# A change to a kernel

A Trainium2 kernel in Tile. Each change is traced through the code before it is run; then its result is given, and at the end why.

## The inputs

From the reference program:

~~~python
D_MODEL = 1024
BATCH = 1
SEQ = 1024
DEPTH = 2
DEC_BATCH = 1
DEC_SEQ = 64
PAST_LEN = 512
CHUNK = 64
N_MIXERS = 2
N_ATTN_LAYERS = (DEPTH + 1) // 2
N_SSM_LAYERS = DEPTH // 2
N_HEADS = 16
N_KV_HEADS = 4
HEAD_DIM = D_MODEL // N_HEADS
Q_PER_KV = N_HEADS // N_KV_HEADS
QKV_DIM = (N_HEADS + 2 * N_KV_HEADS) * HEAD_DIM
ROT_DIM = HEAD_DIM // 4
ROPE_THETA = 500000.0
WINDOW = 128
BAND_CHUNKS = WINDOW // CHUNK
GROUP_SIZE = 16
N_GROUPS = D_MODEL // GROUP_SIZE
STATE_DIM = 64
D_FF = 2816
CONV_WIDTH = 3
NORM_EPS = 1e-6
NEG_INF = -1e30
kernel_name = 'swa_sink_s5_convffn_stream_step'
_drawn_inputs = setup_inputs
def setup_inputs(seed: int = 0) -> dict:
    key = jax.random.key(seed)
    ks = iter(jax.random.split(key, 40))
    f32 = jnp.float32
    def nrm(shape, scale=1.0):
        return jax.random.normal(next(ks), shape, f32) * scale
    na, ns = N_ATTN_LAYERS, N_SSM_LAYERS
    win_rows = min(WINDOW, PAST_LEN)
    lam_im = jnp.pi * jnp.arange(STATE_DIM, dtype=f32)[None, None, :] + nrm((ns, N_GROUPS, STATE_DIM), 0.01)
    return {
        'x_prompt': nrm((BATCH, SEQ, D_MODEL)),
        'x_sample': nrm((DEC_BATCH, DEC_SEQ, D_MODEL)),
        'cache_k': nrm((na, DEC_BATCH, win_rows, N_KV_HEADS, HEAD_DIM)),
        'cache_v': nrm((na, DEC_BATCH, win_rows, N_KV_HEADS, HEAD_DIM)),
        'state_ssm_re': nrm((ns, DEC_BATCH, N_GROUPS, STATE_DIM), 0.5),
        'state_ssm_im': nrm((ns, DEC_BATCH, N_GROUPS, STATE_DIM), 0.5),
        'cache_conv': nrm((DEPTH, DEC_BATCH, CONV_WIDTH - 1, 2 * D_FF)),
        'g_pre_mix': 1.0 + nrm((DEPTH, D_MODEL), 0.05),
        'g_post_mix': 1.0 + nrm((DEPTH, D_MODEL), 0.05),
        'g_pre_ffn': 1.0 + nrm((DEPTH, D_MODEL), 0.05),
        'g_post_ffn': 1.0 + nrm((DEPTH, D_MODEL), 0.05),
        'w_qkv': nrm((na, D_MODEL, QKV_DIM), D_MODEL ** -0.5),
        'b_qkv': nrm((na, QKV_DIM), 0.02),
        'attn_sinks': nrm((na, N_HEADS), 0.5),
        'w_o': nrm((na, D_MODEL, D_MODEL), D_MODEL ** -0.5),
        'b_o': nrm((na, D_MODEL), 0.02),
        'ssm_lam_re': -0.5 + nrm((ns, N_GROUPS, STATE_DIM), 0.01),
        'ssm_lam_im': lam_im,
        'ssm_log_dt': jax.random.uniform(next(ks), (ns, N_GROUPS), f32, math.log(1e-3), math.log(1e-1)),
        'ssm_b_re': nrm((ns, N_GROUPS, STATE_DIM, GROUP_SIZE), (2 * GROUP_SIZE) ** -0.5),
        'ssm_b_im': nrm((ns, N_GROUPS, STATE_DIM, GROUP_SIZE), (2 * GROUP_SIZE) ** -0.5),
        'ssm_c_re': nrm((ns, N_GROUPS, GROUP_SIZE, STATE_DIM), (2 * STATE_DIM) ** -0.5),
        'ssm_c_im': nrm((ns, N_GROUPS, GROUP_SIZE, STATE_DIM), (2 * STATE_DIM) ** -0.5),
        'ssm_d': nrm((ns, D_MODEL)),
        'w_glu': nrm((ns, D_MODEL, 2 * D_MODEL), D_MODEL ** -0.5),
        'b_glu': nrm((ns, 2 * D_MODEL), 0.02),
        'w_up': nrm((DEPTH, D_MODEL, 2 * D_FF), D_MODEL ** -0.5),
        'conv_w': nrm((DEPTH, CONV_WIDTH, 2 * D_FF), CONV_WIDTH ** -0.5),
        'conv_b': nrm((DEPTH, 2 * D_FF), 0.02),
        'w_down': nrm((DEPTH, D_FF, D_MODEL), D_FF ** -0.5),
    }
def setup_inputs(seed=0):
    import zlib
    import numpy as np
    out = dict(_drawn_inputs(seed))
    spreads = {}
    factors = {'attn_sinks': 8.0, 'ssm_lam_re': 15.91, 'b_glu': 3.101}
    for name, (base, spread) in spreads.items():
        noise = np.random.default_rng([zlib.crc32(name.encode()), seed]).standard_normal(out[name].shape)
        drawn = base * np.exp(spread * noise) if base else spread * noise
        out[name] = jnp.asarray(drawn.astype(out[name].dtype))
    for name, factor in factors.items():
        out[name] = (out[name] * factor).astype(out[name].dtype)
    return out
~~~

## The kernel

This version passes the check below. Parts that the changes do not touch are left out, as marked.

~~~python
import math
from contextlib import ExitStack, contextmanager
import concourse.bass as bass
import concourse.tile as tile
from concourse import mybir
from concourse._compat import with_exitstack
F32 = mybir.dt.float32
F32R = mybir.dt.float32r
I32 = mybir.dt.int32
AF = mybir.ActivationFunctionType
ALU = mybir.AluOpType
AX = mybir.AxisListType
P = 128
D = 1024
KD = 8
SEQ, DEC, PAST = 1024, 64, 512
T = SEQ + DEC
BLK = [(0, 384), (384, 384), (768, 320)]
DFF = 2816
KF = DFF // P
MAGIC = 0x5F3759DF
AHEAD = 2
LOW = 1500
NC_ = 137
OBC, OCC, OTB = 128, 256, 384
PRM = 660
HALVES = ((slice(0, 64), slice(64, 128)), (slice(64, 128), slice(0, 64)))
class Core:
    def __init__(self, ctx, tc, a):
        self.ctx, self.tc, self.nc, self.a = ctx, tc, tc.nc, a
        nc = self.nc
        pool = lambda n, **k: ctx.enter_context(tc.tile_pool(name=n, bufs=1, **k))
        self.ready, self.wsrc = [], [("w_qk", 8), ("w_qk", 9), ("w_v", 0), ("w_v", 1)] + [("w_qk", m) for m in range(KD)]
        self.wsrc += [("w_o", m) for m in range(KD)]
        for i in range(2):
            for c in range(KF // 2 + 1):
                if c < KF // 2:
                    self.wsrc += [("w_up", i, m + e) for m in (2 * c, 2 * c + 1) for e in (0, KF)]
                if c > 0:
                    self.wsrc += [("w_down", i, 2 * c - 2 + e) for e in range(2)]
            if i == 0:
                self.wsrc.append(None)
                self.wsrc += [("w_glu", m + e) for m in range(KD) for e in (0, KD)]
        self.const = pool("const")
        self.wts = pool("wts")
        self.blk = pool("blk")
        self.yp = pool("yp")
        self.tmp = pool("tmp")
        self.small = pool("small")
        self.ps = pool("ps", space=bass.MemoryType.PSUM)
        self.dram = pool("dr", space=bass.MemoryType.DRAM)
        jp = self.col_minus_row()
        self.ident = self.const.tile([P, P], F32, name="ident")
        nc.vector.tensor_scalar(self.ident, jp, 0.0, None, op0=ALU.is_equal)
        self.ones = self.const.tile([P, 1], F32, name="ones")
        nc.vector.memset(self.ones, 1.0 / D)
        self.eps = self.const.tile([P, 1], F32, name="eps")
        nc.vector.memset(self.eps, 1e-6)
        pp = a["pp"]
        self.pp = self.const.tile([P, pp.shape[1]], F32, name="ppt")
        nc.gpsimd.dma_start(self.pp, pp)
        self.nsnk = self.const.tile([P, 8], F32, name="nsnk")
        nc.vector.tensor_scalar(self.nsnk, self.pp[:, PPO["snk"]:PPO["snk"] + 8], -1.0, None, op0=ALU.mult)
    def col_minus_row(self):
        jp = self.t4([P, P], "jp", I32)
        self.nc.gpsimd.iota(jp, pattern=[[1, P]], base=0, channel_multiplier=-1)
        return jp
    def bt(self, pool, b, name, dt=F32):
        n = BLK[b][1]
        if b < 2:
            return pool.tile([P, KD, n], dt, name=name, tag=pool.name + "A", bufs=4 if pool is self.blk else 2)
        return pool.tile([P, KD, n], dt, name=name, tag=pool.name + "B", bufs=2 if pool is self.blk else 1)
    def t4(self, shape, name, dt=F32):
        return self.tmp.tile(shape, dt, name=name, tag="t4", bufs=5)
    def big(self, shape, name, dt=F32R):
        return self.wts.tile(shape, dt, name=name, tag="big", bufs=6)
    @contextmanager
    def later(self, n):
        p = self.tc.cur_priority
        self.tc.cur_priority = p + n
        yield
        self.tc.cur_priority = p
    @contextmanager
    def boundary(self):
        with self.tc.tile_pool(name="bd", bufs=1) as self.bd:
            yield
    def n2(self, n, name):
        return self.bd.tile([P, 2, n], F32, name=name, bufs=2)
    def pt(self, shape, name):
        return self.prep.tile(shape, F32, name=name, tag="pt", bufs=2)
    def mm_ps(self, name="mm"):
        return self.ps.tile([P, 512], F32, name=name, tag="mm", bufs=6)
    def sm_ps(self, name="sm"):
        return self.ps.tile([P, 512], F32, name=name, tag="sm", bufs=2)
    @staticmethod
    def staged(units, lag=1):
        live = []
        for u in units + [None] * 8:
            if u is not None:
                live.append(u)
            for v in list(reversed(live)):
                if next(v, StopIteration) is StopIteration:
                    live.remove(v)
    @staticmethod
    def tail_order(n, k):
        return [(m, b) for m in range(n - k) for b in range(3)] + [(m, b) for b in range(3) for m in range(n - k, n)]
    def unit(self, src):
        self.load_ahead(1 + AHEAD)
        x, w = self.ready.pop(0)
        assert x is src or x == src, "order of use"
        return w
    def load_ahead(self, n):
        while len(self.wsrc) and len(self.ready) < n and self.wsrc[0] is not None:
            x = self.wsrc.pop(0)
            self.ready.append((x, self.load_unit(x)))
    def load_unit(self, src):
        nc = self.nc
        ap = self.a[src[0]]
        for i in src[1:]:
            ap = ap[i]
        raw = self.wts.tile([P, D], F32, name="raw", bufs=2)
        nc.sync.dma_start(raw, ap)
        w = self.big([P, 2, D], "whl")
        nc.scalar.activation(w[:, 0], raw, AF.Copy)
        nc.vector.tensor_sub(w[:, 1], raw, w[:, 0].bitcast(F32))
        return w
    def mm3(self, out, w, sl, xh, xl, start, stop):
        nc = self.nc
        nc.tensor.matmul(out, w[:, 0, sl], xl, start=start, stop=False)
        nc.tensor.matmul(out, w[:, 0, sl], xh, start=False, stop=False)
        nc.tensor.matmul(out, w[:, 1, sl], xh, start=False, stop=stop)
    def rstd(self, src, n, tag, root, extra=False, bcast=True):
        nc = self.nc
        acc = self.n2(n, tag)
        nc.scalar.activation(acc, src[:, 0:2], AF.Square)
        for q in range(1, 4):
            sq = self.n2(n, tag)
            nc.scalar.activation(sq, src[:, 2 * q:2 * q + 2], AF.Square)
            nc.vector.tensor_add(acc, acc, sq)
        nc.vector.tensor_add(acc[:, 0], acc[:, 0], acc[:, 1])
        cuts = [(c, min(c + P, n)) for c in range(0, n, P)] + ([(n - P, n)] if extra else [])
        pr = self.sm_ps("pr")
        st = pr[:, 384:]
        for i, (c, e) in enumerate(cuts):
            nc.tensor.matmul(st[:e - c, i:i + 1], acc[:, 0, c:e], self.ones, start=True, stop=True)
        nt = len(cuts)
        v = self.small.tile([P, 4, 4], F32, name="nv" + tag, bufs=1 if tag == "sqa" else 3)
        x, hx, r, t = (v[:, i, :nt] for i in range(4))
        if root:
            k, w = n // P, n % P
            parts = [(slice(0, P), slice(0, k))]
            if w:
                nc.vector.memset(v, 1.0)
                parts += [(slice(0, w), slice(k, k + 1))] + ([(slice(0, P), slice(k + 1, nt))] if extra else [])
            for p, c in parts:
                nc.scalar.activation(x[p, c], st[:, :nt][p, c], AF.Sqrt, bias=self.eps[p])
                nc.vector.tensor_scalar(hx[p, c], st[:, :nt][p, c], 1e-6, -0.5, op0=ALU.add, op1=ALU.mult)
            nc.vector.reciprocal(r, x)
            self.refine(r, t, hx)
        else:
            self.inv_root(n, extra, nt, st, v, x, hx, r, t)
        for i, (c, e) in enumerate(cuts[:(n + P - 1) // P] if bcast else []):
            w = e - c
            nc.tensor.transpose(pr[:, c:e], r[:w, i:i + 1].to_broadcast([w, P]), self.ident[:w, :w])
        return pr, r
    def refine(self, r, t, hx):
        nc = self.nc
        nc.vector.tensor_mul(t, r, r)
        nc.vector.tensor_mul(t, t, hx)
        nc.vector.scalar_tensor_tensor(r, t, 1.5, r, op0=ALU.add, op1=ALU.mult)
    def inv_root(self, n, extra, nt, st, v, x, hx, r, t):
# ... lines 172 to 185 left out
        for _ in range(3):
            self.refine(r, t, hx)
    def pre_norm(self, xt, b, g, rb, root=True, extra=False):
        nc = self.nc
        t0, n = BLK[b]
        hh, hl = self.bt(self.blk, b, "hh", F32R), self.bt(self.blk, b, "hl", F32R)
        for k in range(KD):
            gk = g[:, k:k + 1]
            nc.scalar.activation(hh[:, k], xt[:, k], AF.Copy, scale=gk)
            nc.vector.scalar_tensor_tensor(hl[:, k], xt[:, k], gk, hh[:, k].bitcast(F32), op0=ALU.mult, op1=ALU.subtract)
        pr, r = self.rstd(xt, n, "sqb", root, extra)
        nc.scalar.activation(rb[:, t0:t0 + n], pr[:, :n], AF.Copy)
        return hh, hl, r
    def post_norm(self, y, b, g, xsrc, root, roomy):
        nc = self.nc
        n = BLK[b][1]
        xs = []
        for q in range(0, 4, 2) if roomy else range(4):
            w = 4 if roomy else 2
            xl = self.big([P, w, n], "xl", F32) if roomy else self.n2(n, "xl")
            nc.sync.dma_start(xl, xsrc[:, 2 * q:2 * q + w])
            xs += [xl[:, i:i + 2] for i in range(0, w, 2)]
        pr, _ = self.rstd(y, n, "sqa", root)
        for q in range(4):
            for k in range(2 * q, 2 * q + 2):
                nc.vector.scalar_tensor_tensor(y[:, k], y[:, k], g[:, k:k + 1], pr[:, :n], op0=ALU.mult, op1=ALU.mult)
            (nc.vector if q % 2 else nc.gpsimd).tensor_add(y[:, 2 * q:2 * q + 2], y[:, 2 * q:2 * q + 2], xs[q])
    def ffn(self, i, h, rb, after, side=None):
        nc, tc, a = self.nc, self.tc, self.a
        off = PPO
        cw = lambda j, m: self.pp[:, off["cw"] + (i * 3 + j) * 44 + m:off["cw"] + (i * 3 + j) * 44 + m + 1]
        cb = lambda m: self.pp[:, off["cb"] + i * 44 + m:off["cb"] + i * 44 + m + 1]
        y = [None] * 3
        cst = self.small.tile([P, 44, 2, 2], F32, name="cst", bufs=1)
        def up_start(m):
            w = self.unit(("w_up", i, m))
            u = self.t4([P, T + 4], "u")
            nc.vector.memset(u[:, 0:2], 0.0)
            c0 = off["cc"] + (i * 44 + m) * 2
            nc.vector.tensor_copy(u[:, SEQ + 2:SEQ + 4], self.pp[:, c0:c0 + 2])
            return w, u
        def up_block(w, u, b):
            t0, n = BLK[b]
            ps = self.mm_ps()
            for k in range(KD):
                self.mm3(ps[:, :n], w, slice(k * P, (k + 1) * P), h[b][0][:, k], h[b][1][:, k], k == 0, k == KD - 1)
            np_ = min(n, SEQ - t0)
            nc.vector.tensor_mul(u[:, t0 + 2:t0 + 2 + np_], rb[:, t0:t0 + np_], ps[:, :np_])
            if np_ < n:
                nc.vector.tensor_mul(u[:, SEQ + 4:], rb[:, SEQ:], ps[:, np_:n])
        def up_tile(m):
            if m in first:
# ... lines 238 to 242 left out
            nc.vector.tensor_copy(cst[:, m], bass.AP(tensor=u.tensor, offset=u[:, SEQ:SEQ + 2].offset,
                                                     ap=[u.ap[0], [T + 2 - SEQ, 2], [1, 2]]))
            t = self.t4([P, T + 2], "t")
            nc.scalar.activation(t, u[:, 0:T + 2], AF.Identity, bias=cb(m), scale=cw(0, m))
            nc.vector.scalar_tensor_tensor(t, u[:, 1:T + 3], cw(1, m), t, op0=ALU.mult, op1=ALU.add)
            nc.vector.scalar_tensor_tensor(t, u[:, 2:T + 4], cw(2, m), t, op0=ALU.mult, op1=ALU.add)
            return t
        def g_tile(f):
            ta = up_tile(f)
            nc.scalar.activation(ta, ta, AF.Gelu_apprx_tanh)
            tb = up_tile(KF + f)
            nc.vector.tensor_mul(ta[:, :SEQ], ta[:, :SEQ], tb[:, :SEQ])
            nc.vector.tensor_mul(ta[:, SEQ + 2:], ta[:, SEQ + 2:], tb[:, SEQ + 2:])
            gp = self.big([P, 2, T], "g")
            for s, d, n in ((0, 0, SEQ), (SEQ + 2, SEQ, DEC)):
                nc.scalar.activation(gp[:, 0, d:d + n], ta[:, s:s + n], AF.Copy)
                nc.vector.tensor_sub(gp[:, 1, d:d + n], ta[:, s:s + n], gp[:, 0, d:d + n].bitcast(F32))
            return gp
        def down(c, gs, last):
            ws = [self.unit(("w_down", i, 2 * c + k)) for k in range(2)]
            def part(b):
                t0, n = BLK[b]
                if c == 0:
                    y[b] = self.bt(self.yp, b, "y")
# ... lines 267 to 284 left out
        for c in range(KF // 2):
            gs = []
            f_ = 2 * c
            for k in range(2):
                gs.append(g_tile(2 * c + k))
                for _ in range(1 if f_ + k < 3 else 2):
                    if side is not None:
                        with self.later(LOW):
                            next(side, None)
            if prev is not None:
                down(c - 1, prev, False)
            prev = gs
        nc.gpsimd.dma_start(a["o_conv"][i], cst.rearrange("p m s j -> p (m s j)"))
        if side is not None:
            for _ in side:
                pass
            self.pms = [self.ssm_pm(q) for q in range(2)]
        with self.boundary():
            down(KF // 2 - 1, prev, True)
    def attention(self, h, rb, after):
        nc, tc, a = self.nc, self.tc, self.a
        off = PPO
        with tc.tile_pool(name="at", bufs=1) as ap:
            kT = ap.tile([P, 2, T + P], F32, name="kT")
            vt = ap.tile([P, 10, 2 * P], F32, name="vt")
            cs = self.big([P, 2, T], "cs", F32)
            bv = self.t4([P, 2 * P], "bv")
            nc.gpsimd.dma_start(cs, a["rope"])
            nc.gpsimd.dma_start(bv, a["b_v"].to_broadcast([P, 2 * P]))
            nc.gpsimd.dma_start(kT[:, :, T:], a["cache_k"])
            nc.gpsimd.dma_start(vt[:, 9], a["cache_v"])
            swap = [i + 8 if i < 8 else i - 8 if i < 16 else i for i in range(32)]
            q = [None] * 3
            def rope_tile(m, dst):
                w = self.unit(("w_qk", m))
                for b, (t0, n) in enumerate(BLK):
                    ps = self.mm_ps()
                    for k in range(KD):
                        self.mm3(ps[:, :n], w, slice(k * P, (k + 1) * P), h[b][0][:, k], h[b][1][:, k], k == 0, k == KD - 1)
                    x = self.t4([P, 2, n], "rx")
                    bc = off["bqkv"] + m
                    nc.vector.tensor_mul(x[:, 0], rb[:, t0:t0 + n], ps[:, :n])
                    nc.scalar.activation(x[:, 0], x[:, 0], AF.Identity, bias=self.pp[:, bc:bc + 1])
                    nc.vector.stream_shuffle(x[:, 1], x[:, 0], swap)
# ... lines 329 to 331 left out
            for p in range(2):
                rope_tile(8 + p, lambda b: kT[:, p, BLK[b][0]:BLK[b][0] + BLK[b][1]])
            wv = [self.unit(("w_v", i)) for i in range(2)]
            for tt in range(9):
                b = min(tt // 3, 2)
                o = tt * P - BLK[b][0] if tt < 8 else BLK[2][1] - P
                ps = self.mm_ps()
                for k in range(KD):
# ... lines 340 to 355 left out
            for m in range(8):
                rope_tile(m, lambda b: q[b][:, m])
            oh = [None] * 3
            def scores(c, p):
                b = min(c // 6, 2)
                t0 = c * 64 - BLK[b][0]
                odd = c == 16 or c % 2 == 1
                nk = 64 * min(c + 1, 3) if c < 16 else 192
# ... lines 364 to 370 left out
                first = 1 if c < 2 else 0
                qb = self.t4([P, 4, 2, 64], "qb")
                nc.gpsimd.memset(qb[:64, :, 1], 0.0)
                nc.gpsimd.memset(qb[64:, :, 0], 0.0)
# ... lines 375 to 386 left out
                s4 = self.small.tile([P, 5, 4], F32, name="s4", bufs=3)
                mx, nm, sm, es, rr = (s4[:, i] for i in range(5))
                sps = []
                for jj in range(2):
# ... lines 391 to 394 left out
                    nc.vector.tensor_reduce(mx[:, 2 * jj:2 * jj + 2], ps, axis=AX.X, op=ALU.max)
                    sps.append(ps)
                snk = self.pp[:, off["snk"] + p * 4:off["snk"] + p * 4 + 4]
                nc.vector.scalar_tensor_tensor(nm, mx, -0.125, self.nsnk[:, p * 4:p * 4 + 4], op0=ALU.mult, op1=ALU.min)
# ... lines 399 to 406 left out
                pv = pt[:, :, e0:e0 + nk // 64].rearrange("q j e k -> q j (e k)")
                nc.vector.tensor_mul(pv, pv, rr[:, :, None].to_broadcast([P, 4, nk]))
                for i in range(first, 2):
                    ps = self.mm_ps("tps")
# ... lines 411 to 419 left out
                for e in range(2):
                    for i in range(first, 2):
                        nc.tensor.matmul(po[64 * e:64 * e + 64, :256],
                                         vt[:, tiles[i], (2 * p + e) * 64:(2 * p + e) * 64 + 64],
                                         tT[:, i].rearrange("k (j a q) -> k a j q", j=4, a=2)[:, e], start=i == first, stop=i == 1)
                if oh[b] is None:
                    oh[b] = self.bt(self.blk, b, "oh", F32R), self.bt(self.blk, b, "ol", F32R)
                oo = [x[:, p * 4:p * 4 + 4, t0:t0 + 64] for x in oh[b]]
# ... lines 428 to 432 left out
        ws = {}
        with self.boundary():
            for m, b in self.tail_order(KD, 5):
                t0, n = BLK[b]
                if m not in ws:
                    ws[m] = self.unit(("w_o", m))
                w = ws[m]
# ... lines 440 to 447 left out
    def ssm_setup(self):
        nc, a = self.nc, self.a
        NG = 64
        self.prm = self.dram.tile([P, NG, PRM], F32, name="prm")
        self.kd = self.dram.tile([NG * 32, 15, 16], F32, name="kd")
        self.sd = self.dram.tile([P, NG, 2, 16], F32, name="sd")
        self.cf = self.const.tile([P, 5, NG], F32, name="cf")
        self.sg = self.const.tile([P, 2], F32, name="sg")
        nc.vector.memset(self.sg[:64, 0:1], -1.0)
        nc.vector.memset(self.sg[64:, 0:1], 1.0)
        nc.vector.memset(self.sg[:64, 1:2], 1.0)
        nc.vector.memset(self.sg[64:, 1:2], -1.0)
    def ssm_small(self):
        nc, a = self.nc, self.a
        V = nc.vector
        NG = 64
        ta = self.prep.tile([P, 4, 2, 138], F32, name="tab").rearrange("p a b c -> p (a b c)")[:, :12 * NG].rearrange("p (a g) -> p a g", a=12)
        tb = self.prep.tile([P, 4, P], F32, name="t2").rearrange("p a b -> p (a b)")[:, :4 * NG].rearrange("p (a g) -> p a g", a=4)
        pw = [self.pt([P, NG, 16], f"pw{i}") for i in range(2)]
        nc.sync.dma_start(ta[:, 0:3], a["s_lam"])
        lr, li = ta[:, 0], ta[:, 1]
        T1, T2, T3, T4_ = (tb[:, i] for i in range(4))
        ts = lambda o, i, s1, o1, s2=None, o2=None: V.tensor_scalar(o, i, s1, s2, op0=o1, **({"op1": o2} if o2 is not None else {}))
        MUL, ADD, SUB = ALU.mult, ALU.add, ALU.subtract
        def exp(out, x):
            big = 12582912.0 + 127.0
            ts(T1, x, 1.4426950408889634, MUL, big, ADD)
            ts(T2, T1, big, SUB)
            V.scalar_tensor_tensor(T3, T2, -0.693145751953125, x, op0=MUL, op1=ADD)
            V.scalar_tensor_tensor(T3, T2, -1.42860677e-6, T3, op0=MUL, op1=ADD)
            V.tensor_scalar(T1.bitcast(I32), T1.bitcast(I32), 23, None, op0=ALU.logical_shift_left)
            ts(T2, T3, 1.0 / 40320, MUL)
            for k in range(7, 0, -1):
                V.scalar_tensor_tensor(T2, T2, 1.0 / math.factorial(k), T3, op0=ADD, op1=MUL)
            V.scalar_tensor_tensor(out, T2, 1.0, T1, op0=ADD, op1=MUL)
# ... lines 483 to 525 left out
        for o, x, y, op in ((crb, lr, li, ADD), (ci, li, lr, SUB)):
            u, v = (nr, pi[:, :, 1]) if op is ADD else (pi[:, :, 1], nr)
            V.tensor_mul(T1, u, lr)
            V.tensor_mul(T2, v, li)
# ... lines 530 to 550 left out
        for i in range(2):
            nc.sync.dma_start(self.sd[:, :, i], pw[i])
    def ssm_chunk(self, q):
        nc, a = self.nc, self.a
        G, V = nc.gpsimd, nc.vector
        g0 = 4 * q
        gs = slice(g0, g0 + 4)
        if q == 0:
            z = self.pt([P, 8, 112], "z0")
            G.memset(z, 0.0)
            for e in range(2):
                nc.sync.dma_start(self.kd[e * D:e * D + D, 0:7].rearrange("(b p) t i -> p b (t i)", p=P), z)
        bc = self.prep.tile([P, 4, 144], F32, name="bc", bufs=1)
        pw = self.prep.tile([P, 4, 2, 16], F32, name="pw")
        nc.sync.dma_start(pw, self.sd[:, gs])
        nc.sync.dma_start(bc[:, :, 0:80], a["s_bc"][:, gs])
        bs, bw, ca, cb = (bc[:, :, 16 * i:16 * i + 16] for i in range(4))
        bb, b2, nb = bc[:, :, 80:112], bc[:, :, 112:128], bc[:, :, 128:144]
        t1 = self.pt([P, 2, 4, P], "t1")
        tmp = t1[:, 0]
        t2 = self.prep.tile([P, 4, P], F32, name="t2")
        cf = lambda i: self.cf[:, i, gs, None].to_broadcast([P, 4, 16])
        nc.vector.memset(bb[:, :, 16:], 0.0)
        nc.vector.tensor_mul(bb[:, :, :16], bs, cf(0))
# ... lines 575 to 580 left out
        nc.vector.tensor_scalar(nb, cb, -1.0, None, op0=ALU.mult)
        row = lambda x: x[:, :, :, None].to_broadcast([P, 4, 16, 8])
        pwr = lambda i, k: pw[:, :, i, None, k:k + 8].to_broadcast([P, 4, 16, 8])
        pp = self.pt([P, 4, P], "pp")
        v4 = lambda x: x.rearrange("p g (i t) -> p g i t", i=16)
        V.tensor_mul(v4(pp), row(ca), pwr(0, 1))
        V.tensor_mul(v4(tmp), row(nb), pwr(1, 1))
        V.tensor_add(pp, pp, tmp)
        nc.sync.dma_start(self.prm[:, gs, OCC:OCC + P], pp)
        kps = self.sm_ps("kps")
        for e in range(4):
# ... lines 592 to 594 left out
        kt = self.prep.tile([P, P + 16], F32, name="kt")
# ... lines 596 to 600 left out
        nc.vector.tensor_add(kt[:, 0:16], dm, kps[:, 0:16])
        nc.sync.dma_start(self.kd[g0 * 32:g0 * 32 + P, 7:].rearrange("j t i -> j (t i)"), kt[:, 0:P])
        w = t1[:, 1]
        for s in range(8):
            ws = v4(w)[:, :, :, s]
            pk = lambda i: pw[:, :, i, 7 - s:8 - s].to_broadcast([P, 4, 16])
            V.tensor_mul(ws, bb[:, :, :16], pk(0))
            V.tensor_mul(v4(tmp)[:, :, :, s], b2, pk(1))
        V.tensor_add(w, w, tmp)
        wps = self.sm_ps("wps")
        for e in range(4):
            nc.tensor.transpose(wps[:, e * P:e * P + P], w[:, e], self.ident)
        b3 = self.pt([P, 4, P], "b3")
        nc.scalar.activation(b3, wps.rearrange("p (g n) -> p g n", g=4), AF.Copy)
        nc.sync.dma_start(self.prm[:, gs, OBC:OBC + P], b3)
        tab = self.prep.tile([P, 4, 2, 138], F32, name="tab")
        c, s = tab[:, :, 0], tab[:, :, 1]
        G.memset(c[:, :, 0:1], 1.0)
        G.memset(s[:, :, 0:1], 0.0)
        G.tensor_copy(tab[:, :, :, 1], pw[:, :, :, 9])
        for m in range(7):
            n = 1 << m
            lo, hi = slice(1, n + 1), slice(n + 1, 2 * n + 1)
            pc, psn = (pw[:, :, i, 9 + m:10 + m].to_broadcast([P, 4, n]) for i in range(2))
            tt = t2[:, :, 0:n]
            G.tensor_mul(c[:, :, hi], c[:, :, lo], pc)
            G.tensor_mul(tt, s[:, :, lo], psn)
            G.tensor_sub(c[:, :, hi], c[:, :, hi], tt)
            G.tensor_mul(s[:, :, hi], c[:, :, lo], psn)
            G.tensor_mul(tt, s[:, :, lo], pc)
            G.tensor_add(s[:, :, hi], s[:, :, hi], tt)
        G.tensor_copy(tab[:, :, :, 129:138], tab[:, :, :, 0:9])
        nc.gpsimd.dma_start(self.prm[:, gs, OTB:OTB + 276], tab.rearrange("p g o c -> p g (o c)"))
    def ssm_toeplitz(self, q):
        nc = self.nc
        tl, tp = self.pt([P, 8, P], "tl"), self.pt([P, 8, P], "tp")
        kd = self.kd
        for s in range(8):
            src = bass.AP(tensor=kd.tensor, offset=kd[8 * q * 32:8 * q * 32 + 1, 7 - s].offset, ap=[[240, 16], [7680, 8], [1, P]])
            dst = tl.rearrange("(j s) g f -> j s g f", s=8)[:, s]
            nc.sync.dma_start(dst, src)
        nc.scalar.activation(tp.rearrange("p g (i t) -> p g i t", i=16), tl.rearrange("p g (t i) -> p g i t", i=16), AF.Copy)
        nc.sync.dma_start(self.prm[:, 8 * q:8 * q + 8, 0:P], tp)
    def ssm_prep(self):
        self.prep_ctx = self.tc.tile_pool(name="prep", bufs=1)
        self.prep = self.prep_ctx.__enter__()
        self.ssm_small()
        yield
        for q in range(16):
            self.ssm_chunk(q)
            yield
            if q % 2 == 1:
                self.ssm_toeplitz(q // 2)
                if q < 15:
                    yield
        self.prep_ctx.__exit__(None, None, None)
    def ssm_norm(self, xt, b, g):
        nc = self.nc
        t0, n = BLK[b]
        segs = [(0, n, 48 * b)] if b < 2 else [(0, 256, 96), (256, 320, 129)]
        if b == 0:
            self.hd = self.dram.tile([D, 8, NC_], F32, name="hd")
            self.xs = [self.blk.tile([P, 2, 8, NC_], F32, name="xs", tag="blkA", bufs=4) for _ in range(4)]
            for t in self.xs:
                nc.gpsimd.memset(t[:, :, :, 128:129], 0.0)
        for q in range(4):
            for k in range(2):
                kk = 2 * q + k
                for u, v, c in segs:
                    nc.scalar.activation(self.xs[q][:, k, :, c:c + (v - u) // 8].rearrange("p s c -> p c s"),
                                         xt[:, kk, u:v].rearrange("p (c s) -> p c s", s=8), AF.Copy, scale=g[:, kk:kk + 1])
            if b == 2:
                nc.sync.dma_start(self.hd[2 * q * P:2 * q * P + 2 * P].rearrange("(k p) s c -> p k (s c)", p=P),
                                  self.xs[q].rearrange("p k s c -> p k (s c)"))
        ps, r = self.rstd(xt, n, "sqb", True, bcast=False)
        if b == 0:
            jp = self.col_minus_row()
            sel = self.t4([P, 330], "sel")
            self.lsel, self.dsel, self.ex, self.rs = sel[:, :128], sel[:, 128:144], sel[:, 144:192], sel[:, 192:329]
            nc.vector.tensor_scalar(jp, jp, 7, None, op0=ALU.bitwise_and)
            nc.vector.tensor_scalar(self.lsel, jp, 0.0, None, op0=ALU.is_equal)
            dj = self.t4([P, 16], "dj", I32)
            nc.gpsimd.iota(dj, pattern=[[-8, 16]], base=0, channel_multiplier=1)
            nc.vector.tensor_scalar(dj, dj, 3, None, op0=ALU.arith_shift_right)
            nc.vector.tensor_scalar(self.dsel, dj, 0.0, None, op0=ALU.is_equal)
            nc.vector.memset(self.rs[:, 128:129], 0.0)
        ex = self.ex
        nt = (n + P - 1) // P
        for i in range(nt):
            w = min(P, n - i * P)
            nc.vector.tensor_scalar(ex[:w, 16 * i:16 * i + w // 8], self.dsel[:w, :w // 8], r[:w, i:i + 1], None, op0=ALU.mult)
            nc.tensor.matmul(ps[:, 16 * i:16 * i + w // 8], self.lsel[:w], ex[:w, 16 * i:16 * i + w // 8], start=True, stop=True)
        if b < 2:
            nc.scalar.activation(self.rs[:, 48 * b:48 * b + 48], ps[:, :48], AF.Copy)
        else:
            nc.scalar.activation(self.rs[:, 96:128], ps[:, :32], AF.Copy)
            nc.scalar.activation(self.rs[:, 129:137], ps[:, 32:40], AF.Copy)
    def ssm_load(self, q):
        nc = self.nc
        u = self.yp.tile([P, 16, NC_], F32, name="U", tag="ypB" if q == 2 else "ypA", bufs=1 if q == 2 else 2)
        for k in range(2):
            uk = u[:, 8 * k:8 * k + 8]
            nc.sync.dma_start(uk, self.hd[(2 * q + k) * P:(2 * q + k) * P + P].rearrange("(g j) s c -> (j s) g c", j=16))
            (nc.gpsimd if q else nc.vector).tensor_mul(uk, uk, self.rs[:, None, :].to_broadcast([P, 8, NC_]))
        return u
    def ssm_pm(self, q):
        pool, tag, n = (self.blk, "blkB", 2) if q < 2 else (self.wts, "big", 6)
        pm = pool.tile([P, 2, PRM], F32, name="pm", tag=tag, bufs=n)
        self.nc.sync.dma_start(pm, self.prm[:, 2 * q:2 * q + 2])
        return pm
    def ssm(self, after):
        nc, tc, a = self.nc, self.tc, self.a
        off = PPO
        yd = self.dram.tile([D, 8, NC_], F32, name="yd")
        zh, zl = [None] * 3, [None] * 3
        with tc.tile_pool(name="ss", bufs=1) as sp:
            us = [self.ssm_load(q) for q in range(3)]
            U = lambda g: us[g // 16][:, g % 16]
            h0 = sp.tile([P, 64], F32, name="h0")
            nc.gpsimd.dma_start(h0, a["s_h0"])
            fin = sp.tile([P, 2, 64, 2], F32, name="fin")
            ys = [None]
            def batch(q):
                if q == 8:
                    us.append(self.ssm_load(3))
                pm = self.pms[q] if q < 2 else self.ssm_pm(q)
                if q == 31:
                    self.wsrc.pop(0)
                    self.load_ahead(AHEAD)
                cos, sin = pm[:, :, OTB:OTB + 138], pm[:, :, OTB + 138:OTB + 276]
                p1 = self.mm_ps("p1")
                v2 = lambda x: x[:, 0:2 * NC_].rearrange("p (g c) -> p g c", g=2)
                for e in range(2):
                    nc.tensor.matmul(v2(p1)[:, e], pm[:, e, OBC:OBC + P], U(2 * q + e), start=True, stop=True)
                wk = sp.tile([P, 2, 274], F32, name="wk", bufs=3)
                A, t = v2(wk[:, 0]), v2(wk[:, 1])
                nc.vector.tensor_mul(A, cos[:, :, 1:], v2(p1))
                for x, y in HALVES:
                    nc.vector.tensor_mul(t[y], sin[x, :, 1:], v2(p1)[x])
                nc.gpsimd.tensor_sub(A, A, t)
                yield
                gt = sp.tile([P, 3, 2, 138], F32, name="gt", bufs=3)
                G, gc, gs = gt[:, 0], gt[:, 1], gt[:, 2]
                nc.gpsimd.memset(G[:, :, 0:1], 0.0)
                nc.gpsimd.tensor_copy(G[:, :, 129:130], h0[:, 2 * q:2 * q + 2, None])
                for e in range(2):
                    rho = self.cf[:, 4, 2 * q + e:2 * q + e + 1]
                    nc.vector.tensor_tensor_scan(G[:, e, 1:129], rho.to_broadcast([P, 128]), A[:, e, 0:128], 0.0, ALU.mult, ALU.add)
                    nc.vector.tensor_tensor_scan(G[:, e, 130:138], rho.to_broadcast([P, 8]), A[:, e, 129:137],
                                                 h0[:, 2 * q + e:2 * q + e + 1], ALU.mult, ALU.add)
                nc.vector.tensor_mul(gc, G, cos)
                for x, y in HALVES:
                    nc.gpsimd.tensor_mul(gs[y], G[x], sin[x])
                for o in range(2):
                    x = gt[:, 1 + o, :, 128:138]
                    nc.scalar.copy(fin[:, o, 2 * q:2 * q + 2], bass.AP(tensor=x.tensor, offset=x.offset, ap=[x.ap[0], [138, 2], [9, 2]]))
                yield
                p3 = self.mm_ps("p3")
                for e in range(2):
                    nc.tensor.matmul(v2(p3)[:, e], pm[:, e, 0:P], U(2 * q + e), start=True, stop=False)
                    nc.tensor.matmul(v2(p3)[:, e], pm[:, e, OCC:OCC + P], gc[:, e, 0:NC_], start=False, stop=False)
                    nc.tensor.matmul(v2(p3)[:, e], pm[:, e, OCC:OCC + P], gs[:, e, 0:NC_], start=False, stop=True)
                if q % 4 == 0:
                    ys[0] = self.t4([P, 8, NC_], "ys")
                nc.scalar.activation(ys[0][:, 2 * (q % 4):2 * (q % 4) + 2], v2(p3), AF.Copy)
                if q % 4 == 3:
                    kt = q // 4
                    nc.scalar.dma_start(yd[kt * P:kt * P + P].rearrange("(g i) t c -> (i t) g c", i=16), ys[0])
                    yf = self.t4([P, 8, NC_], "yf")
                    nc.sync.dma_start(yf, yd[kt * P:kt * P + P])
                    z = self.t4([P, T], "z")
                    yv = yf.rearrange("p t c -> p c t")
                    nc.scalar.activation(z[:, 0:SEQ].rearrange("p (c t) -> p c t", t=8), yv[:, 0:128], AF.Gelu_apprx_tanh)
                    nc.scalar.activation(z[:, SEQ:].rearrange("p (c t) -> p c t", t=8), yv[:, 129:137], AF.Gelu_apprx_tanh)
                    for b, (t0, n) in enumerate(BLK):
                        if kt == 0:
                            zh[b], zl[b] = self.bt(self.blk, b, "zh", F32R), self.bt(self.blk, b, "zl", F32R)
# ... lines 778 to 780 left out
            fo = sp.tile([P, P], F32, name="fo")
# ... lines 782 to 784 left out
        ws = {}
        with self.boundary():
            for m, b in self.tail_order(KD, 2):
                t0, n = BLK[b]
                if m not in ws:
                    ws[m] = self.unit(("w_glu", m)), self.unit(("w_glu", m + KD))
                wa, wb = ws[m]
# ... lines 792 to 794 left out
                for ps, w in ((pb, wb), (pa, wa)):
                    for k in range(KD):
                        self.mm3(ps[:, :n], w, slice(k * P, (k + 1) * P), zh[b][:, k], zl[b][:, k], k == 0, k == KD - 1)
                sg = self.t4([P, n], "sg")
                bg = off["bglu"] + m
                nc.scalar.activation(sg, pb[:, :n], AF.Sigmoid, bias=self.pp[:, bg + 8:bg + 9])
# ... lines 801 to 803 left out
PPO = {}
def pp_layout():
    o = 0
    for n, w in (("g", 64), ("snk", 8), ("bqkv", 10), ("bo", 8), ("bglu", 16), ("cw", 2 * 3 * 44), ("cb", 88), ("cc", 176)):
        PPO[n] = o
        o += w
    return o
PPW = pp_layout()
def host_inputs(z):
    import numpy as np
    f = lambda v: np.asarray(v)
    col = lambda v: np.ascontiguousarray(v.reshape(-1, P).T)
    x = np.concatenate([f(z["x_prompt"])[0], f(z["x_sample"])[0]], 0)
    out = {"x": np.ascontiguousarray(x.T.reshape(KD, P, T).transpose(1, 0, 2))}
# ... lines 818 to 824 left out
                 np.ascontiguousarray(cc.reshape(2, 2, 44, P).transpose(3, 0, 2, 1)).reshape(P, -1)]
    out["pp"] = np.concatenate(parts, 1)
    out["w_up"] = np.ascontiguousarray(f(z["w_up"]).reshape(2, KD, P, 44, P).transpose(0, 3, 2, 1, 4)).reshape(2, 44, P, D)
    out["w_down"] = f(z["w_down"]).reshape(2, KF, P, D)
    unit = lambda w: np.ascontiguousarray(w.reshape(KD, P, -1, P).transpose(2, 1, 0, 3)).reshape(-1, P, D)
    wq = f(z["w_qkv"])[0]
    out["w_qk"] = unit(wq[:, qk])
    out["w_v"] = np.ascontiguousarray(wq[:, 1280:].reshape(2, 4, P, 256).transpose(0, 2, 1, 3)).reshape(2, P, D)
    out["w_o"] = unit(f(z["w_o"])[0][qc])
    out["b_v"] = f(z["b_qkv"])[:, 1280:]
    out["cache_k"] = np.ascontiguousarray(f(z["cache_k"])[0, 0].reshape(P, 2, P).transpose(2, 1, 0))
    out["cache_v"] = f(z["cache_v"])[0, 0].reshape(P, 256)
    pos = np.concatenate([np.arange(SEQ), PAST + np.arange(DEC)]).astype(np.float32)
    inv = np.power(np.float32(500000.0), -np.arange(8, dtype=np.float32) * np.float32(0.125))
    ang = (pos[None, :] * inv[:, None]).astype(np.float32)
    rope = np.zeros((2, 64, 2, T), np.float32)
    rope[:, :, 0] = 1.0
    rope[:, 0:8, 0] = rope[:, 8:16, 0] = np.cos(ang)
    rope[:, 0:8, 1] = -np.sin(ang)
    rope[:, 8:16, 1] = np.sin(ang)
    dup = lambda v: np.concatenate([v, v], 0)
    lam = [dup(f(z[n])[0].T) for n in ("ssm_lam_re", "ssm_lam_im")] + [np.broadcast_to(f(z["ssm_log_dt"]), (P, 64))]
    out["s_lam"] = np.ascontiguousarray(np.stack(lam, 1))
    br, bi = (f(z[n])[0].transpose(1, 0, 2) for n in ("ssm_b_re", "ssm_b_im"))
    cr, ci = (f(z[n])[0].transpose(2, 0, 1) for n in ("ssm_c_re", "ssm_c_im"))
    st = lambda u, v: np.concatenate([u, v], 0)
    dd = np.broadcast_to(f(z["ssm_d"]).reshape(1, 64, 16), (P, 64, 16))
    out["s_bc"] = np.ascontiguousarray(np.concatenate([st(br, bi), st(bi, br), st(cr, ci), st(ci, cr), dd], 2))
    out["s_h0"] = np.ascontiguousarray(np.concatenate([f(z["state_ssm_re"])[0, 0].T, f(z["state_ssm_im"])[0, 0].T], 0))
    out["w_glu"] = unit(f(z["w_glu"])[0])
    out["rope"] = rope.reshape(P, 2, T)
    return out
OUTS = {"o_y": (P, KD, T), "o_conv": (2, P, 176), "o_kp": (P, 2, P), "o_ks": (P, 2, P), "o_vp": (P, 256), "o_vs": (P, 256), "o_st": (P, P)}
def build(tc, a):
    nc = tc.nc
    with ExitStack() as ctx:
        c = Core(ctx, tc, a)
        g = lambda j: c.pp[:, PPO["g"] + j * 8:PPO["g"] + j * 8 + 8]
        cols = lambda v: [v[:, :, t0:t0 + n] for t0, n in BLK]
        xin = cols(a["x"])
        xd = [c.dram.tile([P, KD, T], F32, name=f"x{i}") for i in range(3)]
        h = []
        rb = c.t4([P, T], "rb")
        with c.boundary():
            for b in range(3):
                xt = c.bt(c.yp, b, "y")
                for q in range(4):
                    nc.gpsimd.dma_start(xt[:, 2 * q:2 * q + 2], xin[b][:, 2 * q:2 * q + 2])
                h.append(c.pre_norm(xt, b, g(0), rb, extra=b == 2))
        c.ssm_setup()
        def then(post, xs, xo, pre):
            nxt = [None] * 3
            rb, ys = [], []
            def f(b, y):
                c.post_norm(y, b, g(post), xs[b], post != 5, post in (3, 7))
                nc.sync.dma_start(xo[b], y)
                ys.append(y)
                if pre is not None and b:
                    second(b - 1)
                    if b == 2:
                        second(2)
            def second(b):
                if pre == 4:
                    c.ssm_norm(ys[b], b, g(pre))
                else:
                    if b == 0:
                        rb.append(c.t4([P, T], "rb"))
                    nxt[b] = c.pre_norm(ys[b], b, g(pre), rb[0], pre != 6)
            return f, nxt, rb
        f, n1, r1 = then(1, xin, cols(xd[0]), 2)
        c.attention(h, rb, f)
        f, _, _ = then(3, cols(xd[0]), cols(xd[1]), 4)
        c.ffn(0, n1, r1[0], f, c.ssm_prep())
        f, n2, r2 = then(5, cols(xd[1]), cols(xd[2]), 6)
        c.ssm(f)
        f, _, _ = then(7, cols(xd[2]), cols(a["o_y"]), None)
        c.ffn(1, n2, r2[0], f)
def kernel(**inputs):
    import numpy as np
    import concourse.bacc as _bacc
    from concourse.bass_utils import run_bass_kernel_spmd as _run
    arr = host_inputs(inputs)
    nc = _bacc.Bacc("TRN2", target_bir_lowering=False, num_devices=1)
    a = {k: nc.dram_tensor("in_" + k, v.shape, F32, kind="ExternalInput").ap() for k, v in arr.items()}
    for k, s in OUTS.items():
        a[k] = nc.dram_tensor("out_" + k, s, F32, kind="ExternalOutput").ap()
    with tile.TileContext(nc, schedule_with_timeline_sim=True) as tc:
        build(tc, a)
    r = _run(nc, [{"in_" + k: v for k, v in arr.items()}], core_ids=[0]).results[0]
    y = np.ascontiguousarray(r["out_o_y"].transpose(1, 0, 2).reshape(D, T).T)
    kk = lambda n: np.ascontiguousarray(r[n].transpose(2, 1, 0)).reshape(1, 1, P, 4, 64)
    vv = lambda n: r[n].reshape(1, 1, P, 4, 64)
    st = lambda h, j: np.ascontiguousarray(r["out_o_st"].reshape(2, 64, 64, 2)[h, :, :, j].T)[None, None]
    cv = r["out_o_conv"].reshape(2, P, 44, 2, 2).transpose(3, 0, 4, 2, 1).reshape(2, 2, 1, 2, 5632)
    return (y[None, :SEQ], y[None, SEQ:], kk("out_o_kp"), vv("out_o_vp"), kk("out_o_ks"), vv("out_o_vs"),
            st(0, 0), st(1, 0), st(0, 1), st(1, 1), cv[0], cv[1])
~~~

## The check

Each version is built for the chip and then run in the instruction-level simulator with its race detector on. The run must end, and the outputs must be finite and agree with the reference within bounds. A version can fail by a data race, a semaphore race, a deadlock, NaN or inf, wrong values, a read of memory that it has not written, or a refusal by the build. The simulator fills memory that was never written with NaN and refuses most reads of bytes that still belong to an earlier tile. Tile gives a tile its slot at its first write; tiles of one tag take their slots in the order in which the code first writes them, while other ready work may be reordered; a deadlock over slots is found when the kernel is built.

## Change 1, to the kernel above

~~~diff
--- before.py
+++ after.py
@@ -1,5 +1,5 @@
 import math
-from contextlib import ExitStack, contextmanager
+from contextlib import ExitStack, contextmanager, nullcontext
 import concourse.bass as bass
 import concourse.tile as tile
 from concourse import mybir
@@ -654,7 +654,7 @@
                 if q < 15:
                     yield
         self.prep_ctx.__exit__(None, None, None)
-    def ssm_norm(self, xt, b, g):
+    def ssm_bounce(self, xt, b, g):
         nc = self.nc
         t0, n = BLK[b]
         segs = [(0, n, 48 * b)] if b < 2 else [(0, 256, 96), (256, 320, 129)]
@@ -672,6 +672,9 @@
             if b == 2:
                 nc.sync.dma_start(self.hd[2 * q * P:2 * q * P + 2 * P].rearrange("(k p) s c -> p k (s c)", p=P),
                                   self.xs[q].rearrange("p k s c -> p k (s c)"))
+    def ssm_norm(self, xt, b):
+        nc = self.nc
+        n = BLK[b][1]
         ps, r = self.rstd(xt, n, "sqb", True, bcast=False)
         if b == 0:
             jp = self.col_minus_row()
@@ -700,13 +703,14 @@
         u = self.yp.tile([P, 16, NC_], F32, name="U", tag="ypB" if q == 2 else "ypA", bufs=1 if q == 2 else 2)
         for k in range(2):
             uk = u[:, 8 * k:8 * k + 8]
-            nc.sync.dma_start(uk, self.hd[(2 * q + k) * P:(2 * q + k) * P + P].rearrange("(g j) s c -> (j s) g c", j=16))
-            (nc.gpsimd if q else nc.vector).tensor_mul(uk, uk, self.rs[:, None, :].to_broadcast([P, 8, NC_]))
+            self.last_u = nc.sync.dma_start(uk, self.hd[(2 * q + k) * P:(2 * q + k) * P + P].rearrange("(g j) s c -> (j s) g c", j=16))
+            nc.vector.tensor_mul(uk, uk, self.rs[:, None, :].to_broadcast([P, 8, NC_]))
         return u
     def ssm_pm(self, q):
         pool, tag, n = (self.blk, "blkB", 2) if q < 2 else (self.wts, "big", 6)
         pm = pool.tile([P, 2, PRM], F32, name="pm", tag=tag, bufs=n)
-        self.nc.sync.dma_start(pm, self.prm[:, 2 * q:2 * q + 2])
+        with self.tc.issue_after(self.last_u.ins) if q > 4 else nullcontext():
+            self.nc.sync.dma_start(pm, self.prm[:, 2 * q:2 * q + 2])
         return pm
     def ssm(self, after):
         nc, tc, a = self.nc, self.tc, self.a
@@ -714,7 +718,9 @@
         yd = self.dram.tile([D, 8, NC_], F32, name="yd")
         zh, zl = [None] * 3, [None] * 3
         with tc.tile_pool(name="ss", bufs=1) as sp:
-            us = [self.ssm_load(q) for q in range(3)]
+            us = [self.ssm_load(q) for q in range(2)]
+            self.spill()
+            us.append(self.ssm_load(2))
             U = lambda g: us[g // 16][:, g % 16]
             h0 = sp.tile([P, 64], F32, name="h0")
             nc.gpsimd.dma_start(h0, a["s_h0"])
@@ -877,19 +883,23 @@
             rb, ys = [], []
             def f(b, y):
                 c.post_norm(y, b, g(post), xs[b], post != 5, post in (3, 7))
+                ys.append(y)
+                if pre == 4:
+                    c.ssm_bounce(y, b, g(pre))
+                    if b == 2:
+                        for i in range(3):
+                            c.ssm_norm(ys[i], i)
+                        c.spill = lambda: nc.sync.dma_start(xo[2], ys[2])
+                        return
                 nc.sync.dma_start(xo[b], y)
-                ys.append(y)
-                if pre is not None and b:
+                if pre not in (None, 4) and b:
                     second(b - 1)
                     if b == 2:
                         second(2)
             def second(b):
-                if pre == 4:
-                    c.ssm_norm(ys[b], b, g(pre))
-                else:
-                    if b == 0:
-                        rb.append(c.t4([P, T], "rb"))
-                    nxt[b] = c.pre_norm(ys[b], b, g(pre), rb[0], pre != 6)
+                if b == 0:
+                    rb.append(c.t4([P, T], "rb"))
+                nxt[b] = c.pre_norm(ys[b], b, g(pre), rb[0], pre != 6)
             return f, nxt, rb
         f, n1, r1 = then(1, xin, cols(xd[0]), 2)
         c.attention(h, rb, f)
~~~

### Trace

1. Diff by hunk.
- Import: adds `nullcontext`.
- `ssm_norm` splits into `ssm_bounce` (`hd`, `self.xs`, tag `blkA`) and `ssm_norm(xt, b)` (`rstd`, `sel`, `rs`, one `sm` bank per call).
- `ssm_load`: keeps the handle of the last sync DMA in `self.last_u`; every multiply by `rs` goes to VectorE.
- `ssm_pm`: for `q > 4` the pm load is traced inside `issue_after(self.last_u.ins)`.
- `ssm`: loads U0 and U1, then `self.spill()`, then U2.
- `then`: for `pre == 4`, bounces block by block, runs three norms at b = 2, and defers the store of `ys[2]` to `c.spill`.

2. Names. `last_u` is read only when `q > 4`, because the conditional expression evaluates one arm. The early calls `self.ssm_pm(q) for q in range(2)` in `ffn` take `nullcontext()`, before any `ssm_load`. `c.spill` is set in f at b = 2, and `c.ssm(f)` follows `c.ffn(0, ...)`. The lambda captures that call's own `xo` and `ys`. All names exist at first use.

3. Bounce. Is `hd` complete before a U load reads it? At b = 0 the four `xs` tiles get column 128 zeroed. Segments fill columns 0..47 (b 0), 48..95 (b 1), then 96..127 and 129..136 (b 2). That is all 137 columns, and the four `hd` stores are traced at b = 2. The U loads come later and depend on them through DRAM tracking. The four `blkA` slots held `h` of blocks 0 and 1, whose last reader is the last `up_tile`; the loop containing it is traced before the final `down`. This place is sound.

4. Norms. Do the three y tiles survive until b = 2? `ypA` has 2 slots for y0 and y1, and `ypB` has 1 for y2; the next `ypA` writer is U0, later in the code. `self.bd` is still open, since f runs under `with self.boundary()` (the body of `part` is partly left out). `sel` is written at i = 0, before `dsel`, `lsel` and `ex` are read at i = 1 and 2. `rs` receives 0..47, 48..95, 96..127, 129..136, and 128 from the memset: 137 columns. The `sm` tag has two slots, and the third norm waits for the first's `ACT` read of `ps[:, :48]`, which waits on nothing newer.

5. Spill. U0 and U1 take the slots of y0 and y1, whose stores to `xo[0]` and `xo[1]` are traced earlier in f. U2 takes the slot of y2; `self.spill()` stores y2, so the store is an accessor of y2 that the release waits for. The later read of `xd[1]` in `post_norm` of `then(5, ...)` follows the write in the trace. No lost residual and no missing order.

6. Multiply on VectorE: SBUF operands both, from partition 0, with `rs` as a broadcast view. It is a legal `tensor_tensor` form. Tile adds the waits between it and the matmuls.

7. Now the edge. For q = 5, 6, 7 the value of `last_u` is U2's second DMA. U2 needs y2 released, which needs the spill and the norms; none of these needs pm(5) or later. Those edges can be met.

8. q = 8. `batch(8)` first runs `us.append(self.ssm_load(3))`, which overwrites `self.last_u` with U3's second DMA, and only then calls `self.ssm_pm(8)`. So pm(8) may be issued on SP only after U3's load. When can U3 be loaded? Its tag is `ypA`, two slots, held by U0 and U1. U0 covers g = 0..15, that is batches 0..7, and U1 batches 8..15. U3 therefore waits for every reader of U0, including the `p3` matmuls of batches 6 (g 12, 13) and 7 (g 14, 15).

9. Where do those matmuls stand relative to batch 8? The call that drives `batch` is among the left-out lines (778 to 780), but `batch` has two yields and `staged` is the printed driver for such generators. With `list(reversed(live))`, the trip that appends batch 8 has live = [6, 7, 8] and runs batch 8 part 1, batch 7 part 2, batch 6 part 3. The next trip runs batch 9 part 1, batch 8 part 2, batch 7 part 3. First writes of tag `mm` thus go p1(8), p3(6), p1(9), p3(7).

10. Does p3(6) have to wait for p1(8)? Both come from `mm_ps`, tag `mm`, and tiles of one tag are first written in code order, so yes, although six slots exist. The first write of p1(8) is `nc.tensor.matmul(v2(p1)[:, e], pm[:, e, OBC:OBC + P], U(2 * q + e), ...)`, which reads pm(8).

11. Closing the chain: pm(8) after U3's load (new edge); U3's load after release of U0; release of U0 after p3(6) and p3(7); p3(6) after p1(8) by tag order; p1(8) after pm(8). That is a cycle. Could another slot break it? U1 is needed by batches 8 to 15, hence even later; U2 is in `ypB`. Before the change, pm(8) and U3 had different tags and no data in common, so the scheduler could issue pm(8) while U3's load waited for a slot. The `with self.tc.issue_after(...)` line removes exactly that freedom. Nothing in the chain depends on timing.

12. Would a purely sequential driver avoid it? If batch 7 ended before batch 8 began, U0 would be free in time; the yields and the newest-first driver speak against that, though the unseen call leaves some doubt.

13. Remaining places: pm(9) to pm(31) hang on the same U3 DMA and add nothing earlier. The `wsrc.pop(0)` at q = 31 is untouched.

14. Weighing: data, coverage and slot use of the split norm hold up. The one fault is the issue edge from pm(8) to U3's load, which forms a cycle through U0's release and the `mm` tag order. The forecast is a deadlock over slots, to be found when the kernel is built.

Verdict before the run: it deadlocks (chance of passing: 17 in 100).

### Result

The version deadlocked.

~~~text
DeadlockException: Deadlock detected!
Tile raw_13930 (needed by I-13931, InstDMACopy from kernel.py::122) is waiting for a slot of tag 'raw' (without tag= or offset=, a tile's tag is its name) of pool 'wts' (bufs=2); all of that tag's slots are held by raw_13845, raw_13850.
Tile U_13070 (needed by I-13071, InstDMACopy from kernel.py::706) is waiting for a slot of tag 'ypA' of pool 'yp' (bufs=2); all of that tag's slots are held by U_12823, U_12828.
Tile gt_13157 (needed by I-13158, InstMemset from kernel.py::750) is waiting for a slot of tag 'gt' (without tag= or offset=, a tile's tag is its name) of pool 'ss' (bufs=3); all of that tag's slots are held by gt_13050, gt_13085, gt_13115.
If the tiles on a line above must be live at the same time, raise bufs= for their tag or give some of them another tag.
  line 921, in kernel: with tile.TileContext(nc, schedule_with_timeline_sim=True) as tc:
~~~

## Trying a fix

Steps 8 to 11 found it: U_13070 is U3, refused ypA by U_12823 and U_12828 (U0, U1); gt_13050 keeps batch 6 open. Step 13 errs: p1(9) precedes p3(7), so pm(9) closes a cycle too. No load from pm(8) on may hang on U3.

~~~diff
--- before.py
+++ after.py
@@ -710,5 +710,5 @@
         pool, tag, n = (self.blk, "blkB", 2) if q < 2 else (self.wts, "big", 6)
         pm = pool.tile([P, 2, PRM], F32, name="pm", tag=tag, bufs=n)
-        with self.tc.issue_after(self.last_u.ins) if q > 4 else nullcontext():
+        with self.tc.issue_after(self.last_u.ins) if 4 < q < 8 else nullcontext():
             self.nc.sync.dma_start(pm, self.prm[:, 2 * q:2 * q + 2])
         return pm
~~~

The edges of pm(5), pm(6) and pm(7) all point at U2's load, which the spill and norms allow. From pm(8) on no edge reaches U3, while the tag order of `big` still keeps these loads behind pm(7). So p1(8) and p1(9) can be written, p3(6) and p3(7) follow, and U0 is freed. The risk left is a second fault in the later tail or the split norm, hidden until now; a pass is more likely. Chance of passing: 82 in 100.

The patched version passed the check.

The run confirms that the build completes and the check passes; the patched version was not run on a chip. The patch cures the fault for the check. "No load from pm(8) on may hang on U3" is too wide: p1(10) is traced after p3(7), so this circle does not reach pm(10). The edges of pm(8) to pm(31) are given up. That order rests on the left-out driver call; no edge was tested alone.

## Why change 1 failed

The deciding rule comes from the code and the stated slot rules: an issue-order edge may not put an instruction behind a load whose slot is freed only by work that needs that instruction, same-tag first-write order included. Before the change, pm(8) and U3 had different tags and no data in common, so pm(8) could be issued while U3 waited for its slot. The message shows the held slots; it names neither pm(8) nor the `mm` edge.

On a chip. The build stops while the instructions are being ordered, so no program exists and nothing reaches a chip.

The trace in hindsight. The forecast was right, by the right cause. Steps 8 to 11 decided it, and they hold. Step 13 is false in one point: pm(9) closes a circle of its own, so a cure for pm(8) alone would have left a deadlock. Step 14 calls the edge of pm(8) "the one fault" and so leaves out pm(9) too. Step 9 rested on a left-out line. Step 12's doubt about a sequential driver is answered, by inference, by U0 still being held: such a driver would trace p3(7) before p1(8), so nothing in this chain would keep U0 from being freed. The patched version keeps the split norms, the deferred spill, the VectorE multiply and the edges of pm(5) to pm(7), so the closings of steps 3 to 7 stand in the simulator. The run showed no second fault.

To carry over. When a change adds an issue-order edge behind a DMA handle kept in an attribute, find every rebinding of that handle, and check whether the DMA's slot is freed only by work that needs the newly held instruction, same-tag first-write order included.
